# A change to a kernel

A Trainium2 kernel in Tile. Each change is traced through the code before it is run; then its result is given, and at the end why.

## The inputs

From the reference program:

~~~python
D_MODEL = 1024
BATCH = 1
SEQ = 128
DEPTH = 1
DEC_BATCH = 1
DEC_SEQ = 1024
PAST_LEN = 128
GRID_W = 64
D_RNN = 1024
N_LRU_HEADS = 4
LRU_HEAD_DIM = D_RNN // N_LRU_HEADS
LRU_C = 8.0
CONV_W = 4
CONV_LEFT = 2
CONV_RIGHT = 1
D_FNET = 512
N_FNET_GROUPS = 8
FNET_GROUP_DIM = D_FNET // N_FNET_GROUPS
N_IN = 2 * D_RNN + D_FNET + 2 * D_MODEL
D_FF = ((8 * D_MODEL + 3 * 256 - 1) // (3 * 256)) * 256
EPS = 1e-6
kernel_name = "hybrid_rglru_fnet_diffusion_step"
_drawn_inputs = setup_inputs
def setup_inputs(seed: int = 0) -> dict:
    key = jax.random.key(seed)
    ks = jax.random.split(key, 26)
    f32 = jnp.float32
    nrm = lambda k, s, sc: jax.random.normal(k, s, f32) * sc
    u = jax.random.uniform(ks[15], (DEPTH, 2, D_RNN), f32, minval=0.9, maxval=0.999)
    a0 = u ** (1.0 / LRU_C)
    lru_lambda = jnp.log(a0) - jnp.log1p(-a0)
    return {
        "x_prompt": nrm(ks[0], (BATCH, SEQ, D_MODEL), 1.0),
        "x_sample": nrm(ks[1], (DEC_BATCH, DEC_SEQ, D_MODEL), 1.0),
        "state_lru": nrm(ks[2], (DEC_BATCH, DEPTH, 2, D_RNN), 0.5),
        "c": nrm(ks[3], (DEC_BATCH, D_MODEL), 1.0),
        "c_ctx": nrm(ks[4], (D_MODEL,), 1.0),
        "norm1_g": 1.0 + nrm(ks[5], (DEPTH, D_MODEL), 0.02),
        "norm2_g": 1.0 + nrm(ks[6], (DEPTH, D_MODEL), 0.02),
        "ada_w": nrm(ks[7], (DEPTH, D_MODEL, 6 * D_MODEL), 0.02),
        "ada_b": nrm(ks[8], (DEPTH, 6 * D_MODEL), 0.02),
        "w_in": nrm(ks[9], (DEPTH, D_MODEL, N_IN), D_MODEL ** -0.5),
        "b_in": nrm(ks[10], (DEPTH, N_IN), 0.02),
        "conv_w": nrm(ks[11], (DEPTH, CONV_W, D_RNN), CONV_W ** -0.5),
        "conv_b": nrm(ks[12], (DEPTH, D_RNN), 0.02),
        "lru_wa": nrm(ks[13], (DEPTH, 2, N_LRU_HEADS, LRU_HEAD_DIM, LRU_HEAD_DIM), LRU_HEAD_DIM ** -0.5),
        "lru_ba": nrm(ks[14], (DEPTH, 2, D_RNN), 0.02),
        "lru_wx": nrm(ks[16], (DEPTH, 2, N_LRU_HEADS, LRU_HEAD_DIM, LRU_HEAD_DIM), LRU_HEAD_DIM ** -0.5),
        "lru_bx": nrm(ks[17], (DEPTH, 2, D_RNN), 0.02),
        "lru_lambda": lru_lambda,
        "w_lru_out": nrm(ks[18], (DEPTH, D_RNN, D_MODEL), D_RNN ** -0.5),
        "w_fnet_out": nrm(ks[19], (DEPTH, D_FNET, D_MODEL), D_FNET ** -0.5),
        "w_out": nrm(ks[20], (DEPTH, D_MODEL, D_MODEL), D_MODEL ** -0.5),
        "ffn_w_in": nrm(ks[21], (DEPTH, D_MODEL, 2 * D_FF), D_MODEL ** -0.5),
        "ffn_w_out": nrm(ks[22], (DEPTH, D_FF, D_MODEL), D_FF ** -0.5),
        "final_g": 1.0 + nrm(ks[23], (D_MODEL,), 0.02),
    }
def setup_inputs(seed=0):
    import zlib
    import numpy as np
    out = dict(_drawn_inputs(seed))
    spreads = {}
    factors = {'norm1_g': 4.608, 'norm2_g': 7.801, 'lru_ba': 8.0, 'lru_bx': 7.469, 'final_g': 2.907}
    for name, (base, spread) in spreads.items():
        noise = np.random.default_rng([zlib.crc32(name.encode()), seed]).standard_normal(out[name].shape)
        drawn = base * np.exp(spread * noise) if base else spread * noise
        out[name] = __import__('jax').numpy.asarray(drawn.astype(out[name].dtype))
    for name, factor in factors.items():
        out[name] = (out[name] * factor).astype(out[name].dtype)
    return out
~~~

## The kernel

This version passes the check below. Parts that the changes do not touch are left out, as marked.

~~~python
import math
import sys
from contextlib import ExitStack
import numpy as np
import concourse.bass as bass
import concourse.tile as tile
from concourse import mybir
from concourse._compat import with_exitstack
F32 = mybir.dt.float32
F32R = mybir.dt.float32r
AF = mybir.ActivationFunctionType
ALU = mybir.AluOpType
PSUM = bass.MemoryType.PSUM
DRAM = bass.MemoryType.DRAM
P = 128
D = 1024
KD = D // P
LAT = 1024
CTX = 128
T = LAT + CTX
CH = T // 3
NF = 9 * 64 + CTX
FF = 2816
NJ = FF // P
GRPS = [[0, 1]] + [list(range(s, s + 4)) for s in range(2, NJ, 4)]
EPS = 1e-6
NT = 33
DBG = False
MARGIN = 2.0
_VECS = [("n1g", 8), ("n2g", 8), ("fg", 8), ("b_in", 36), ("cw", 32), ("cb", 8), ("ba", 16), ("bx", 16),
         ("lam", 16), ("st", 16), ("ada_b", 48), ("c", 16)]
VOFF, NV = {}, 0
for _n, _w in _VECS:
    VOFF[_n] = NV
    NV += _w
def v3(ap):
    return ap.rearrange("p (c n) -> p c n", c=3)
class Step:
    def __init__(self, t, pe, post=None, pieces=(), pre=None, before=None, quiet=False):
        self.t, self.pe, self.post, self.pieces, self.pre, self.before = t, pe, post, list(pieces), pre, before
        self.quiet = quiet
        self.cap = 3 - max(1, len(self.pieces))
@with_exitstack
def kernel_body(ctx: ExitStack, tc: tile.TileContext, xT, vecs, cbc, bfb, ada1, ada2, w_in, w_xf, gatew,
                         w_lru, w_fnet, w_out, w_uv, w_ff, w_ff2, dftc, dftx, identd, y_out, st_out):
    nc = tc.nc
    nc_v, nc_a, nc_p, nc_t, nc_s = nc.vector, nc.scalar, nc.gpsimd, nc.tensor, nc.sync
    cst = ctx.enter_context(tc.tile_pool(name="cst", bufs=1))
    wraw = ctx.enter_context(tc.tile_pool(name="wraw", bufs=3))
    whl = ctx.enter_context(tc.tile_pool(name="whl", bufs=3))
    lp = ctx.enter_context(tc.tile_pool(name="lp", bufs=4))
    tp = ctx.enter_context(tc.tile_pool(name="tp", bufs=NT))
    sm = ctx.enter_context(tc.tile_pool(name="sm", bufs=2))
    psz = ctx.enter_context(tc.tile_pool(name="psz", bufs=2, space=PSUM))
    psa = ctx.enter_context(tc.tile_pool(name="psa", bufs=2, space=PSUM))
    dr = ctx.enter_context(tc.tile_pool(name="dr", bufs=1, space=DRAM))
    ctx.enter_context(tc.manual_schedule())
    held = []
    def live():
        held[:] = [t for t in held if sys.getrefcount(t) > 3]
        return len(held)
    def TT(name, dt=F32, shape=(P, T)):
        t = tp.tile(list(shape), dt, name=name, tag="T")
        held.append(t)
        return t
    def LL(name, shape=(P, T)):
        return lp.tile(list(shape), F32, name=name, tag="L")
    def Z(name="z"):
        return psz.tile([P, 3, 512], F32, name=name, tag="z")
    def A(name="a"):
        return psa.tile([P, 512], F32, name=name, tag="a")
    gelu_d = dr.tile([KD, P, T], F32, name="gelu_d")
    p_d = dr.tile([KD, P, T], F32, name="p_d")
    sga_d = dr.tile([KD, P, T], F32, name="sga_d")
    sgb_d = dr.tile([KD, P, T], F32, name="sgb_d")
    gbob_d = dr.tile([KD, P, T], F32, name="gbob_d")
    vec = cst.tile([P, NV], F32, name="vec")
    nc_s.dma_start(vec[:], vecs)
    ident = cst.tile([P, P], F32, name="ident")
    nc_s.dma_start(ident[:], identd)
    adaw = {}
    def ada_load(q):
        adaw[q] = []
        for k in range(0, KD, 2):
            t = TT(f"ada{q}_{k}", shape=(P, 2, 512))
            nc_s.dma_start(t[:], ada1[q, k // 2])
            adaw[q].append(t)
# ... lines 88 to 93 left out
    def V(name, i=0, n=1):
        return vec[:, VOFF[name] + i:VOFF[name] + i + n]
    ones = cst.tile([P, P], F32, name="ones")
    nc_v.memset(ones, 1.0)
    omean = cst.tile([P, 2], F32, name="omean")
    nc_v.memset(omean, 1.0 / D)
    epst = cst.tile([P, 1], F32, name="epst")
    nc_v.memset(epst, EPS)
    stt = cst.tile([P, 16], F32, name="stt")
    s1 = cst.tile([P, 2, 8], F32, name="s1")
    b1 = cst.tile([P, 2, 8], F32, name="b1")
    mod1 = cst.tile([P, 2, 2, 2], F32, name="mod1")
    mods = cst.tile([P, 4, 2, 8], F32, name="mods")
    s2 = cst.tile([P, 2, 8], F32, name="s2")
    spn = cst.tile([P, 16], F32, name="spn")
    spp = cst.tile([P, 16], F32, name="spp")
    csil = cst.tile([P, 16], F32, name="csil")
# ... lines 111 to 113 left out
    state = {"dma": 0, "prep": 0}
    raws, hls = {}, {}
    def piece_dma(i):
        src = pieces[i]
        r = wraw.tile([P, 1024], F32, name="wr", tag="wr")
        nc_s.dma_start(r[:], src)
        raws[i] = r
    cost = {"A": 0.0, "D": 0.0}
    def piece_prep(i):
        r = raws.pop(i)
        h = whl.tile([P, 2, 1024], F32R, name="hl", tag="hl")
        nc_a.copy(h[:, 0], r)
        (nc_p if i in on_pool else nc_v).tensor_sub(h[:, 1], r, h[:, 0].bitcast(F32))
        hls[i] = h
        cost["A"] += 1.1
        cost["D"] += 1.25
    def advance(dma_to, prep_to):
        prep_to = min(prep_to, len(pieces))
        dma_to = min(dma_to, len(pieces))
        while state["prep"] < prep_to:
            if state["dma"] <= state["prep"]:
                piece_dma(state["dma"])
                state["dma"] += 1
            piece_prep(state["prep"])
            state["prep"] += 1
        while state["dma"] < dma_to:
            piece_dma(state["dma"])
            state["dma"] += 1
    def mm3(ps, hl, wk, ks, xhi, xlo, first, last):
        for k in ks:
            whi = hl[:, 0, wk(k) * P:(wk(k) + 1) * P]
            wlo = hl[:, 1, wk(k) * P:(wk(k) + 1) * P]
            passes = ((whi, xhi[k]), (whi, xlo[k]), (wlo, xhi[k]))
            for i, (w, xx) in enumerate(passes):
                for c in range(3):
                    nc_t.matmul(ps[:, c, :CH], w, xx[:, c * CH:(c + 1) * CH],
                                start=(k == first and i == 0), stop=(k == last and i == 2))
    def split(src, hi, lo, eng=None):
        (eng or nc_v.tensor_copy)(hi, src)
        nc_v.tensor_sub(lo, src, hi.bitcast(F32))
    def stat_sum(acc, lo, hi):
        n = (hi - lo) // P
        st = A("st")
        for t in range(n):
            nc_t.matmul(st[:, 2 * t:2 * t + 2], acc[:, lo + t * P:lo + t * P + P], omean[:], start=True, stop=True)
        r = sm.tile([P, 18], F32, name="r", tag="r")
        nc_a.activation(r[:, :2 * n], st[:, :2 * n], AF.Sqrt, bias=epst[:])
        rr = sm.tile([P, 18], F32, name="rr", tag="rr")
        nc_v.reciprocal(rr[:, :2 * n], r[:, :2 * n])
        return rr
    def stat_bcast(rr, dst):
        for t, o in enumerate(dst):
            dg = sm.tile([P, P], F32, name="dg", tag="dg", bufs=4)
            if t % 3 == 2:
                nc_a.mul(dg, ident, rr[:, 2 * t:2 * t + 1])
            else:
                nc_v.tensor_scalar(dg, ident, rr[:, 2 * t:2 * t + 1], None, op0=ALU.mult)
            nc_t.matmul(o, ones[:], dg[:], start=True, stop=True)
    acc = LL("acc")
    nc_a.activation(acc, x[0], AF.Square)
    for k in range(1, KD):
        sq = LL("sq")
        nc_a.activation(sq, x[k], AF.Square)
        nc_v.tensor_add(acc, acc, sq)
    def softplus():
        sp = LL("sp", (P, 144))
        lam = V("lam", 0, 16)
        nl = sp[:, 0:16]
        nc_v.tensor_scalar(nl, lam, -1.0, None, op0=ALU.mult)
        na = sp[:, 16:32]
        nc_v.tensor_tensor(na, nl, lam, op=ALU.min)
        ey = sp[:, 32:48]
        nc_a.activation(ey, na, AF.Exp)
        e2 = sp[:, 48:64]
        nc_v.tensor_scalar(e2, ey, 2.0, None, op0=ALU.add)
        e2r = sp[:, 64:80]
        nc_v.reciprocal(e2r, e2)
        zz = sp[:, 80:96]
        nc_v.tensor_mul(zz, ey, e2r)
        z2 = sp[:, 96:112]
        nc_v.tensor_mul(z2, zz, zz)
        ser = sp[:, 112:128]
        nc_v.memset(ser, 1.0 / 19.0)
        for n in range(17, 0, -2):
            nc_v.tensor_mul(ser, ser, z2)
            nc_v.tensor_scalar(ser, ser, 1.0 / n, None, op0=ALU.add)
        nc_v.tensor_mul(ser, ser, zz)
        pm = sp[:, 128:144]
        nc_v.tensor_scalar(pm, nl, 0.0, None, op0=ALU.max)
        nc_v.scalar_tensor_tensor(spp, ser, 2.0, pm, op0=ALU.mult, op1=ALU.add)
        nc_v.tensor_scalar(spn, spp, -8.0, None, op0=ALU.mult)
        nc_v.tensor_scalar(spp, spp, 8.0, None, op0=ALU.mult)
    hhi, hlo = [None] * KD, [None] * KD
    def ada_quarter(q):
        ps = A("adaps")
        for k in range(KD):
            nc_t.matmul(ps[:2, :], csil[:, 2 * k:2 * k + 2], adaw[q][k // 2][:, k % 2, :],
                        start=(k == 0), stop=(k == KD - 1))
        del adaw[q]
        row = LL("row", (P, 512))
        nc_a.copy(row[:2, :], ps[:2, :])
        return row
    def ada_cols(q, row):
        tr = A("tr")
        for i in range(4):
            nc_t.matmul(tr[:, 2 * i:2 * i + 2], row[:2, i * P:(i + 1) * P], ident[:2, :2], start=True, stop=True)
        trv = tr[:, :8].rearrange("p (s k v) -> p s v k", s=2, k=2)
        ks = slice(2 * q, 2 * q + 2)
        for v in range(2):
            nc_v.tensor_add(b1[:, v, ks], trv[:, 0, v, :], V("ada_b", 2 * q, 2))
            nc_v.scalar_tensor_tensor(s1[:, v, ks], trv[:, 1, v, :], 1.0, V("ada_b", 8 + 2 * q, 2),
                                      op0=ALU.add, op1=ALU.add)
            nc_v.tensor_mul(s1[:, v, ks], s1[:, v, ks], V("n1g", 2 * q, 2))
    def make_h(k):
        nc_a.activation(x[k][:, :LAT], x[k][:, :LAT], AF.Identity, bias=b1[:, 0, k:k + 1], scale=s1[:, 0, k:k + 1])
        nc_a.activation(x[k][:, LAT:], x[k][:, LAT:], AF.Identity, bias=b1[:, 1, k:k + 1], scale=s1[:, 1, k:k + 1])
        hhi[k] = TT(f"hhi{k}", F32R)
        hlo[k] = TT(f"hlo{k}", F32R)
        split(x[k], hhi[k], hlo[k], nc_a.copy)
    bg = []
    def drain(n=0):
        while len(bg) > n:
            bg.pop(0)[0]()
    def zpost_sigmoid_spill(dst, bi):
        def post(ps, m):
            s = TT("sg")
            nc_a.activation(v3(s[:]), ps[:, :, :CH], AF.Sigmoid, bias=V("b_in", bi + m))
            nc_p.dma_start(dst[m], s[:])
            cost["A"] += 1.3
        return post
    def zstep(piece, post, m, hi=None, lo=None, free=False):
        box = {}
        def pe(hl):
            ps = Z()
            box["ps"] = ps
            mm3(ps, hl[0], lambda k: k, range(KD), hi or hhi, lo or hlo, 0, KD - 1)
            if free:
                (hi or hhi).clear()
                (lo or hlo).clear()
        return Step(11.75, pe, lambda: post(box["ps"], m), [piece])
    def yr_post(ps, m):
        s = TT("gel")
        nc_a.activation(v3(s[:]), ps[:, :, :CH], AF.Gelu_apprx_tanh, bias=V("b_in", 8 + m))
        nc_p.dma_start(gelu_d[m], s[:])
        cost["A"] += 1.3
    env = {}
    def ada_dot(w, out):
        for v in range(2):
            nc_v.scalar_tensor_tensor(env["j"], w, 1.0, env["c"][v], op0=ALU.mult, op1=ALU.mult,
                                      accum_out=out[:, v:v + 1])
    def ada_tail_load(part2):
        if part2:
            env["h"] = []
            for k in range(6, 8):
                for part in range(2):
                    t = TT(f"adah{k}{part}", shape=(P, 1024))
                    nc_s.dma_start(t[:], ada2[part, k])
                    env["h"].append(t)
            return
        env["c"] = [TT(f"cb{v}", shape=(P, 1024)) for v in range(2)]
        for v in range(2):
            nc_s.dma_start(env["c"][v][:], cbc[v:v + 1, :].to_broadcast([P, 1024]))
        env["j"] = TT("junk", shape=(P, 1024))
    def ada_tail(k):
        for part in range(2):
            ada_dot(env["h"].pop(0), mod1[:, part, :, k - 6])
        for v in range(2):
            nc_v.tensor_add(b1[:, v, k:k + 1], mod1[:, 0, v, k - 6:k - 5], V("ada_b", k))
            nc_v.scalar_tensor_tensor(s1[:, v, k:k + 1], mod1[:, 1, v, k - 6:k - 5], 1.0, V("ada_b", 8 + k),
                                      op0=ALU.add, op1=ALU.add)
            nc_v.tensor_mul(s1[:, v, k:k + 1], s1[:, v, k:k + 1], V("n1g", k))
    def ada_tasks():
        def load(n):
            t = LL("adar", (P, 1024))
            nc_s.dma_start(t[:], ada2[2 + n // 8, n % 8])
            env[n] = t
        def start():
            load(0)
            load(1)
        def dot(n):
            if n + 2 < 32:
                load(n + 2)
            ada_dot(env[n], mods[:, n // 8, :, n % 8])
            del env[n]
# ... lines 298 to 330 left out
    def gate_steps(b):
# ... lines 332 to 334 left out
        for g in range(4):
            def pe(hl, g=g):
                ps = Z()
                box["ps"] = ps
                if g == 0:
                    box["hl"] = hl[0]
                mm3(ps, box["hl"], lambda k, g=g: 2 * g + k - 2 * hd, (2 * hd, 2 * hd + 1), xchi, xclo,
                    2 * hd, 2 * hd + 1)
            def post(g=g):
                t = TT(f"g{b}_{g}")
                d = g // 2
                nc_a.activation(v3(t[:]), box["ps"][:, :, :CH], AF.Sigmoid,
                                bias=V("ba" if g % 2 == 0 else "bx", 8 * d + b))
                box["g", g] = t
                cost["A"] += 1.3
                if g == 3:
                    bg.extend(lru_tasks(b, box))
                    if b % 2 == 1:
                        for q in (b - 1, b):
                            del xchi[q], xclo[q]
# ... lines 355 to 359 left out
        a, sq = [None, None], [None, None]
        e = {}
        def f_load():
            e["gel"] = LL("gelr")
            nc_s.dma_start(e["gel"][:], gelu_d[b])
        def f_exp(d):
            a[d] = TT(f"a{b}{d}")
            nc_a.activation(a[d], r[d], AF.Exp, scale=spn[:, 8 * d + b:8 * d + b + 1])
        def f_tanh(d):
            nc_a.activation(r[d], r[d], AF.Tanh, scale=spp[:, 8 * d + b:8 * d + b + 1])
        def f_ix(d):
            nc_v.tensor_mul(gi[d], gi[d], xc[b])
        def f_sq(d):
            sq[d] = TT(f"sq{b}{d}")
            nc_a.activation(sq[d], a[d], AF.Square)
        def f_m2(d):
            nc_v.scalar_tensor_tensor(r[d], sq[d], 1.0, r[d], op0=ALU.add, op1=ALU.mult)
        def f_sqrt(d):
            nc_a.activation(r[d], r[d], AF.Sqrt)
# ... lines 379 to 386 left out
                def rv(t, lo, hi):
                    return t[:, lo:hi][:, ::-1]
# ... lines 389 to 393 left out
        def f_rec():
            nc_v.tensor_add(sq[0], sq[0], sq[1])
# ... lines 396 to 412 left out
    F = {}
# ... lines 414 to 421 left out
    def xf_step(hf):
        box = {}
        def pe(hl):
            zs = [Z(), Z()]
            box["zs"] = zs
            for t in range(9):
                ps = zs[t // 6][:, (t % 6) // 2, (t % 2) * 256:(t % 2) * 256 + 256]
                for k in range(KD):
                    hl_k = hl[k // 4]
                    rh = hl_k[:, 0, (k % 4) * 256:(k % 4) * 256 + 256]
                    rl = hl_k[:, 1, (k % 4) * 256:(k % 4) * 256 + 256]
                    def tok(h):
                        if t == 8:
                            return h[:, LAT:]
                        return h[:, t:LAT:8]
                    nc_t.matmul(ps, tok(hhi[k]), rh, start=(k == 0), stop=False)
                    nc_t.matmul(ps, tok(hhi[k]), rl, start=False, stop=False)
                    nc_t.matmul(ps, tok(hlo[k]), rh, start=False, stop=(k == KD - 1))
        def post():
            xs = [TT(f"X{hf}{q}", shape=(P, 4, 256)) for q in range(3)]
            fx["X", hf] = xs
            bias = fx["dx"][:, None, 256 + 256 * hf:512 + 256 * hf]
            for t in range(0, 9, 2):
                n = 2 if t < 8 else 1
                z = box["zs"][t // 6][:, (t % 6) // 2, :n * 256].rearrange("p (a b) -> p a b", a=n)
                nc_v.tensor_add(xs[t // 4][:, t % 4:t % 4 + n, :], z, bias.to_broadcast([P, n, 256]))
            cost["D"] += 3.5
            box.clear()
        return Step(23.5, pe, post, [w_xf[hf, 0], w_xf[hf, 1]], before=xf_before if hf == 0 else None)
    def dft_a(ct):
        def pe(hl):
            X = fx["X", ct // 2]
            c0 = (ct % 2) * P
            u = TT("u", shape=(P, 2, 72, 8))
            uv = u.rearrange("p c n i -> p c i n")
            for q in range(4):
                ps = A()
                for e in range(2):
                    i = 2 * q + e
                    nc_t.matmul(ps[:, e * 144:(e + 1) * 144], X[i // 4][:, i % 4, c0:c0 + P],
                                fx["dc"][:, 0:144], start=True, stop=True)
                pv = ps[:, :288].rearrange("p (e c n) -> p c e n", e=2, c=2)
                nc_a.copy(uv[:, 0, 2 * q:2 * q + 2, :], pv[:, 0])
                nc_v.tensor_copy(uv[:, 1, 2 * q:2 * q + 2, :], pv[:, 1])
            fx["U", ct] = u
            uc = TT("uc", shape=(P, 256))
            ps = A()
            nc_t.matmul(ps[:, :256], X[2][:, 0, c0:c0 + P], fx["dx"][:, 0:256], start=True, stop=True)
            nc_v.tensor_copy(uc, ps[:, :256])
            fx["Uc", ct] = uc
            if ct % 2 == 1:
                del fx["X", ct // 2]
            cost["A"] += 2.0
            cost["D"] += 2.4
        return Step(2.6, pe)
    def dft_b(ct):
        def pe(hl):
            u = fx.pop(("U", ct)).rearrange("p c n i -> p c (n i)")
            va = TT("va", shape=(P, 4, 256))
            vb = TT("vb", shape=(P, 256))
            dc = fx["dc"]
            for q in range(3):
                ps = A()
                n = 2 if q < 2 else 1
                m = P if q < 2 else 64
                for e in range(n):
                    j = 2 * q + e
                    o = ps[:m, e * 256:(e + 1) * 256]
                    nc_t.matmul(o, u[:, 0, P * j:P * j + m], dc[:, 144:400], start=True, stop=False)
                    nc_t.matmul(o, u[:, 1, P * j:P * j + m], dc[:, 400:656], start=False, stop=True)
                if q < 2:
                    (nc_a.copy if q else nc_v.tensor_copy)(va[:, 2 * q:2 * q + 2, :],
                                                           ps[:].rearrange("p (e n) -> p e n", e=2))
                else:
                    nc_v.tensor_copy(vb[:m, :], ps[:m, :256])
            fx["V", ct] = (va, vb)
            cost["A"] += 0.7
            cost["D"] += 1.1
        return Step(4.3, pe)
    def dft_c(ct):
        def pe(hl):
            va, vb = fx.pop(("V", ct))
            uc = fx.pop(("Uc", ct))
            f = TT(f"F{ct}", shape=(P, NF))
            F[ct] = f
            dc = fx["dc"]
            ps = A()
            for e in range(4):
                o = ps[:, e * P:(e + 1) * P]
                nc_t.matmul(o, va[:, e, 0:P], dc[:, 656:784], start=True, stop=False)
                nc_t.matmul(o, va[:, e, P:256], dc[:, 784:912], start=False, stop=True)
            nc_a.copy(f[:, 0:512], ps)
            ps = A()
            o = ps[:, :64]
            nc_t.matmul(o, vb[:64, 0:P], dc[:64, 656:720], start=True, stop=False)
            nc_t.matmul(o, vb[:64, P:256], dc[:64, 784:848], start=False, stop=True)
            o = ps[:, 64:192]
            nc_t.matmul(o, dc[:, 144:272], uc[:, 0:P], start=True, stop=False)
            nc_t.matmul(o, dc[:, 400:528], uc[:, P:256], start=False, stop=True)
            nc_v.tensor_copy(f[:, 512:NF], ps[:, :192])
            cost["A"] += 0.7
            cost["D"] += 0.4
# ... lines 524 to 533 left out
    def load_l(key, src):
        t = LL("ld")
        nc_s.dma_start(t[:], src)
        lbox[key] = t
    def ob_step(m):
        box = {}
        def pe(hl):
            ps = Z()
            box["ps"] = ps
            for k in range(4):
                w = [[hl[0][:, e, (4 * r + k) * P:(4 * r + k + 1) * P] for e in range(2)] for r in range(2)]
                for r, c, lo, n in ((0, 0, 0, 352), (0, 1, 352, 352), (1, 2, 64, 448)):
                    for i, (we, x_) in enumerate(((0, fhi), (0, flo), (1, fhi))):
                        nc_t.matmul(ps[:, c, :n], w[r][we], x_[k][:, lo:lo + n],
                                    start=(k == 0 and i == 0), stop=(k == 3 and i == 2))
        def post():
            g = TT("gbob")
            s = lbox.pop(("sgb", m))
            ps = box["ps"]
            nc_v.tensor_mul(g[:, 0:352], ps[:, 0, :352], s[:, 0:352])
            nc_v.tensor_mul(g[:, 352:576], ps[:, 1, :224], s[:, 352:576])
            nc_v.tensor_mul(g[:, LAT:], ps[:, 1, 224:352], s[:, LAT:])
            def rows(t):
                return t[:, 576:LAT].rearrange("p (r w) -> p r w", w=64)[:, ::-1, :]
            pv = ps[:, 2, :448].rearrange("p (r w) -> p r w", w=64)
            nc_v.tensor_mul(rows(g)[:, :, 63:0:-1], pv[:, :, 1:64], rows(s)[:, :, 63:0:-1])
            nc_v.tensor_mul(rows(g)[:, :, 0:1], pv[:, :, 0:1], rows(s)[:, :, 0:1])
            nc_p.dma_start(gbob_d[m], g[:])
            cost["D"] += 2.2
            if m == KD - 1:
                fhi.clear()
                flo.clear()
        return Step(5.9, pe, post, [w_fnet[m]], pre=lambda: load_l(("sgb", m), sgb_d[m]))
    phi, plo = [None] * KD, [None] * KD
    def p_tasks():
        def f(k):
            t = LL("pl")
            nc_s.dma_start(t[:], p_d[k])
            lbox["p", k] = t
# ... lines 573 to 580 left out
        def __init__(self):
            self.c = [None] * 3
        def __getitem__(self, key):
            c = key[1].start // CH
            return self.c[c]
    mhi, mlo = [Packed() for _ in range(KD)], [Packed() for _ in range(KD)]
    unit = {"a": [None, 3], "b": [None, 3]}
    def unit_new(c):
        u = unit["b" if c == 2 else "a"]
        if u[1] == 3:
            u[0], u[1] = TT("mx", F32R, (P, 3, CH)), 0
        u[1] += 1
        return u[0][:, u[1] - 1, :]
    def oa_post(ps, m):
# ... lines 595 to 598 left out
        for c in range(3):
            sc = s[:, c * CH:(c + 1) * CH]
            mhi[m].c[c] = unit_new(c)
            nc_a.copy(mhi[m].c[c], sc)
# ... lines 603 to 605 left out
        cost["A"] += 1.4
    x2 = [None] * KD
    acc2 = {}
    def resid(dst, ps, gq, m, src, lo, hi):
        e = min(hi, LAT)
        nc_v.scalar_tensor_tensor(dst[:, lo:e], ps[:, :e - lo], mods[:, gq, 0, m:m + 1], src[:, lo:e],
                                  op0=ALU.mult, op1=ALU.add)
        if e < hi:
            nc_v.scalar_tensor_tensor(dst[:, e:hi], ps[:, e - lo:hi - lo], mods[:, gq, 1, m:m + 1], src[:, e:hi],
                                      op0=ALU.mult, op1=ALU.add)
    def resid2(dst, ps, gq, m, src):
        nc_v.scalar_tensor_tensor(dst[:, :768].rearrange("p (c n) -> p c n", c=2), ps[:, 0:2, :CH],
                                  mods[:, gq, 0, m:m + 1], src[:, :768].rearrange("p (c n) -> p c n", c=2),
                                  op0=ALU.mult, op1=ALU.add)
    def accum_sq(m, lo, hi, add, new=None):
        if lo not in acc2:
            if "a" not in acc2:
                acc2["a"] = LL("acc2")
            acc2[lo] = True
            nc_a.activation(acc2["a"][:, lo:hi], x2[m][:, lo:hi], AF.Square)
        else:
            s = (new or LL)("sq2", shape=(P, hi - lo))
            nc_a.activation(s, x2[m][:, lo:hi], AF.Square)
            add(acc2["a"][:, lo:hi], acc2["a"][:, lo:hi], s)
    def mm_chunks(ps, hl, ks, xhi, xlo, cs, bank):
        for k in ks:
            whi = hl[:, 0, k * P:(k + 1) * P]
            wlo = hl[:, 1, k * P:(k + 1) * P]
            for i, (w, xx) in enumerate(((whi, xhi[k]), (whi, xlo[k]), (wlo, xhi[k]))):
                for c in cs:
                    nc_t.matmul(bank(ps, c), w, xx[:, c * CH:(c + 1) * CH],
                                start=(k == 0 and i == 0), stop=(k == KD - 1 and i == 2))
    def wo_step(m, second):
        box = {}
        def pe(hl):
            if not second:
                box["ps"] = Z()
                mm_chunks(box["ps"], hl[0], range(KD), mhi, mlo, (0, 1), lambda ps, c: ps[:, c, :CH])
                if m >= 5:
                    lbox["wo", m] = hl[0]
            else:
                box["ps"] = A()
                w = lbox.pop(("wo", m)) if m >= 5 else hl[0]
                mm_chunks(box["ps"], w, range(KD), mhi, mlo, (2,), lambda ps, c: ps[:, :CH])
            if m == (4 if second else KD - 1):
                for k in range(KD):
                    for c in ((2,) if second else (0, 1)):
                        mhi[k].c[c] = mlo[k].c[c] = None
                unit["b" if second else "a"][0] = None
        def post():
            src = lbox.pop(("x", m, second))
            if not second:
                x2[m] = TT(f"x2_{m}")
                resid2(x2[m], box["ps"], 0, m, src)
                accum_sq(m, 0, 768, nc_v.tensor_add)
                cost["D"] += 1.9
                cost["A"] += 0.9
            else:
                nc_v.scalar_tensor_tensor(x2[m][:, 768:LAT], box["ps"][:, :256], mods[:, 0, 0, m:m + 1],
                                          src[:, :256], op0=ALU.mult, op1=ALU.add)
                nc_v.scalar_tensor_tensor(x2[m][:, LAT:], box["ps"][:, 256:CH], mods[:, 0, 1, m:m + 1],
                                          src[:, 256:CH], op0=ALU.mult, op1=ALU.add)
                accum_sq(m, 768, T, nc_p.tensor_add)
                cost["D"] += 0.7
                cost["A"] += 0.6
        def pre():
            n = CH if second else 768
            t = LL("ld", (P, n))
            nc_s.dma_start(t[:], xT[m][:, 768:] if second else xT[m][:, :768])
            lbox["x", m, second] = t
        return Step(3.95 if second else 7.85, pe, post, [] if second and m >= 5 else [w_out[m]], pre=pre)
    h2hi, h2lo = [None] * KD, [None] * KD
    nb = {}
    def norm2_sum(lo, hi):
        nb["rr"] = stat_sum(acc2["a"], lo, hi)
    def norm2_bcast01():
        z = Z("bc")
        nb["bc"] = z
        stat_bcast(nb["rr"], [z[:, t // 3, (t % 3) * P:(t % 3 + 1) * P] for t in range(6)])
    def norm2_bcast2():
        a = A("bc")
        nb["bc"] = a
        stat_bcast(nb["rr"], [a[:, t * P:(t + 1) * P] for t in range(3)])
    def two(ap):
        return ap.rearrange("p (c n) -> p c n", c=2)
    def norm2_tasks01():
        ts = {}
        def f(k):
            h2hi[k] = TT(f"h2hi{k}", F32R)
            h2lo[k] = TT(f"h2lo{k}", F32R)
            ts[k] = LL("n2t", (P, 768))
            nc_v.scalar_tensor_tensor(two(ts[k][:]), two(x2[k][:, :768]), s2[:, 0, k:k + 1],
                                      nb["bc"][:, 0:2, :CH], op0=ALU.mult, op1=ALU.mult)
            nc_a.activation(h2hi[k][:, :768], ts[k], AF.Identity, bias=mods[:, 1, 0, k:k + 1])
        def g(k):
            if k == 0:
                f(0)
            if k + 1 < KD:
                f(k + 1)
            nc_v.scalar_tensor_tensor(h2lo[k][:, :768], ts.pop(k), mods[:, 1, 0, k:k + 1],
                                      h2hi[k][:, :768].bitcast(F32), op0=ALU.add, op1=ALU.subtract)
        return [((lambda k=k: g(k)), 0.9, 2.0) for k in range(KD)]
    def norm2_all2():
        ts = {}
        parts = ((0, 768, LAT), (1, LAT, T))
        def f(k):
            ts[k] = LL("n2t", (P, CH))
            for v, lo, hi in parts:
                o = slice(lo - 768, hi - 768)
                nc_v.scalar_tensor_tensor(ts[k][:, o], x2[k][:, lo:hi], s2[:, v, k:k + 1], nb["bc"][:, o],
                                          op0=ALU.mult, op1=ALU.mult)
                nc_a.activation(h2hi[k][:, lo:hi], ts[k][:, o], AF.Identity, bias=mods[:, 1, v, k:k + 1])
        f(0)
        for k in range(KD):
            if k + 1 < KD:
                f(k + 1)
            t = ts.pop(k)
            for v, lo, hi in parts:
                nc_v.scalar_tensor_tensor(h2lo[k][:, lo:hi], t[:, lo - 768:hi - 768], mods[:, 1, v, k:k + 1],
                                          h2hi[k][:, lo:hi].bitcast(F32), op0=ALU.add, op1=ALU.subtract)
    shi, slo = {}, {}
    fbox = {}
    def u_post(ps, j):
        s = LL("sil")
        nc_a.activation(v3(s[:]), ps[:, :, :CH], AF.Silu)
        fbox["u", j] = s
        cost["A"] += 1.3
    def v_post(ps, j):
        s = fbox["u", j]
        nc_v.tensor_mul(v3(s[:]), ps[:, :, :CH], v3(s[:]))
        cost["D"] += 1.4
    def s_split(j):
        shi[j] = TT("shi", F32R)
        slo[j] = TT("slo", F32R)
        split(fbox.pop(("u", j)), shi[j], slo[j])
        cost["D"] += 2.1
    def fo_step(gi, m, split_after):
        js = GRPS[gi]
        n = len(js)
        per = 8 // n
        box = {}
        def pe(hl):
            ps = Z()
            box["ps"] = ps
            if m % per == 0:
                fbox["w"] = hl[0]
            mm3(ps, fbox["w"], lambda j: (m % per) * n + j - js[0], js, shi, slo, js[0], js[-1])
        def post():
            resid2(x2[m], box["ps"], 3, m, x2[m])
            resid(x2[m], box["ps"][:, 2, :], 3, m, x2[m], 768, T)
            cost["D"] += 1.6
            if m == KD - 1:
                for j in js:
                    del shi[j], slo[j]
                if split_after is not None:
                    s_split(split_after)
        return Step(1.47 * n, pe, post, [w_ff[gi - 1, m // 2] if n == 4 else w_ff2[m // 4]] if m % per == 0 else [])
    SPANS = ((640, T), (0, CH), (CH, 640))
    def last_step(si, ms):
        lo, hi = SPANS[si]
        js = GRPS[-1]
        box = {}
        def pe(hl):
            if hl:
                fbox["w"] = [(t[:, 0], t[:, 1]) for t in hl]
                r = wraw.tile([P, 1024], F32, name="wr", tag="wr")
                nc_s.dma_start(r[:], w_ff[len(GRPS) - 2, 3])
                wh, wl = TT("wh", F32R, (P, 1024)), TT("wl", F32R, (P, 1024))
                split(r, wh, wl, nc_a.copy)
                fbox["w"].append((wh, wl))
            ps = Z()
            box["ps"] = ps
            for b, m in enumerate(ms):
                w = fbox["w"][m // 2]
                for j in js:
                    o = (m % 2) * 4 + j - js[0]
                    whi, wlo = w[0][:, o * P:(o + 1) * P], w[1][:, o * P:(o + 1) * P]
                    for i, (ww, xx) in enumerate(((whi, shi[j]), (whi, slo[j]), (wlo, shi[j]))):
                        nc_t.matmul(ps[:, b, :hi - lo], ww, xx[:, lo:hi], start=(j == js[0] and i == 0),
                                    stop=(j == js[-1] and i == 2))
        def post():
            for b, m in enumerate(ms):
                resid(x2[m], box["ps"][:, b, :], 3, m, x2[m], lo, hi)
                accum_sq(m, lo, hi, nc_p.tensor_add, TT)
        return Step(0.0, pe, post, [w_ff[len(GRPS) - 2, q] for q in range(3)] if si == 0 and ms[0] == 0 else [])
    def final_bcast(si):
        lo, hi = SPANS[si]
        a = A("bc")
        nb["bc"] = a
        stat_bcast(nb["rr"], [a[:, t * P:(t + 1) * P] for t in range((hi - lo) // P)])
    def final_out(si):
        lo, hi = SPANS[si]
        for k in range(KD):
            t = TT("yt", shape=(P, hi - lo))
            nc_v.scalar_tensor_tensor(t, x2[k][:, lo:hi], V("fg", k), nb["bc"][:, :hi - lo], op0=ALU.mult,
                                      op1=ALU.mult)
            nc_s.dma_start(y_out[k][:, lo:hi], t[:])
    steps = []
    for m in range(KD):
        steps.append(zstep(w_in[8 + m], yr_post, m))
    gbp = zpost_sigmoid_spill(sgb_d, 28)
    gap = zpost_sigmoid_spill(sga_d, 20)
    gs = [zstep(w_in[28 + m], gbp, m) for m in range(KD)] + [zstep(w_in[20 + m], gap, m, free=m == KD - 1) for m in range(KD)]
    def g():
        return gs.pop(0)
    steps += [g(), g()]
    for hd in range(4):
        steps.append(zstep(w_in[2 * hd], xr_post, 2 * hd))
        steps.append(zstep(w_in[2 * hd + 1], xr_post, 2 * hd + 1))
        steps.append(g())
        steps.extend(gate_steps(2 * hd))
        steps.append(g())
        steps.extend(gate_steps(2 * hd + 1))
    steps += [g(), g()]
    steps += [xf_step(0), dft_a(0), xf_step(1), dft_b(0), dft_a(1), g(), dft_c(0), dft_b(1), dft_a(2), g(),
              dft_c(1), dft_b(2), dft_a(3), dft_c(2), dft_b(3), g(), dft_c(3)]
    gs[0].before = f_split
    steps += gs
    ob = [ob_step(m) for m in range(KD)]
    ob[0].before = lambda: bg.extend(p_tasks())
    steps += ob
    oa = []
    for m in range(KD):
        s = zstep(w_lru[m], oa_post, m, phi, plo, m == KD - 1)
        s.pre = lambda m=m: (load_l(("sga", m), sga_d[m]), load_l(("gbob", m), gbob_d[m]))
        oa.append(s)
    oa[0].before = drain
    steps += oa
    wo1 = [wo_step(m, False) for m in range(KD)]
    wo1[6].cap, wo1[7].cap = 1, 0
    steps += wo1
    wo2 = [wo_step(m, True) for m in (7, 6, 5, 0, 1, 2, 3, 4)]
    wo2[0].cap, wo2[1].cap = 0, 1
    wo2[1].before = lambda: norm2_sum(0, 768)
    wo2[2].before = lambda: (norm2_bcast01(), bg.extend(norm2_tasks01()))
    for q, n in ((3, 6), (4, 4), (5, 2), (6, 1), (7, 0)):
        wo2[q].before = lambda n=n: drain(n)
    for q in wo2:
        q.quiet = True
    steps += wo2
    uvs = []
    for j in range(NJ):
        uvs.append([zstep(w_uv[j], u_post, j, h2hi, h2lo), zstep(w_uv[NJ + j], v_post, j, h2hi, h2lo)])
    uv0 = {}
    def uv0_pe(hl):
        drain()
        bank = lambda ps, c: ps[:, c, :CH]
        zu, zv = Z(), Z()
        mm_chunks(zu, hl[0], range(0, 4), h2hi, h2lo, (0, 1), bank)
        norm2_sum(768, T)
        mm_chunks(zu, hl[0], range(4, 8), h2hi, h2lo, (0, 1), bank)
        norm2_bcast2()
# ... lines 858 to 862 left out
    def uv0_post():
        zu, zv = uv0.pop("z")
        u_post(zu, 0)
        v_post(zv, 0)
        s_split(0)
# ... lines 868 to 870 left out
    def add_uv(j, defer):
        u, v = uvs[j]
        if not defer:
            p0 = v.post
            v.post = lambda: (p0(), s_split(j))
        steps.extend([u, v])
        done_uv.add(j)
    for gi, js in enumerate(GRPS):
        for j in js:
            if j not in done_uv:
                add_uv(j, False)
        nxt = GRPS[gi + 1][0] if gi + 1 < len(GRPS) else None
        if nxt is not None:
            add_uv(nxt, True)
        if nxt is not None:
            for m in range(KD):
                steps.append(fo_step(gi, m, nxt))
            continue
        for si in range(3):
            ss = [last_step(si, ms) for ms in ((0, 1, 2), (3, 4, 5), (6, 7))]
            if si == 0:
                ss[0].before = acc2.clear
            else:
                ss[1].before = lambda si=si: norm2_sum(*SPANS[si - 1])
                ss[2].before = lambda si=si: final_bcast(si - 1)
                p2 = ss[2].post
                ss[2].post = lambda si=si, p2=p2: (p2(), final_out(si - 1))
            steps += ss
    ends = []
    for s in steps:
        if s in wo2:
            on_pool.update(range(len(pieces), len(pieces) + len(s.pieces)))
        pieces.extend(s.pieces)
        ends.append(len(pieces))
    advance(2, 0)
    ada_load(1)
    ada_tail_load(0)
    ada_load(2)
    ada_tail_load(1)
    advance(3, 0)
    row = ada_quarter(0)
    ada_cols(0, row)
    advance(3, 2)
    rr = stat_sum(acc, 0, T)
    bcz = Z("bc")
    stat_bcast(rr, [bcz[:, t // 3, (t % 3) * P:(t % 3 + 1) * P] for t in range(9)])
    for k in range(KD):
        nc_v.tensor_mul(v3(x[k][:]), v3(x[k][:]), bcz[:, :, :CH])
    make_h(0)
    make_h(1)
    row = ada_quarter(1)
    ada_cols(1, row)
    hl01 = [hls[0], hls[1]]
    zz01 = [None, None]
    def two_blocks(ks):
        for k in ks:
            for q in range(2):
                if zz01[q] is None:
                    zz01[q] = Z()
                mm3(zz01[q], hl01[q], lambda k: k, [k], hhi, hlo, 0, KD - 1)
    for v in range(2):
        nc_a.activation(env["c"][v], env["c"][v], AF.Silu)
    make_h(2)
    make_h(3)
    row = ada_quarter(2)
    two_blocks([0, 1])
    ada_tail(6)
    ada_cols(2, row)
    two_blocks([2, 3])
    make_h(4)
    make_h(5)
    ada_tail(7)
    two_blocks([4, 5])
    make_h(6)
    make_h(7)
    for q in range(2):
        mm3(zz01[q], hl01[q], lambda k: k, [6, 7], hhi, hlo, 0, KD - 1)
    x.clear()
    del hls[0], hls[1], hl01, row
    yr_post(zz01[0], 0)
    yr_post(zz01[1], 1)
    bg.append((softplus, 0, 5.0))
    bg.extend(ada_tasks())
    tP = 0.0
    cost["A"] = cost["D"] = 0.0
    nprev = 0
    for i in range(2, len(steps)):
        s = steps[i]
        if s.before is not None:
            s.before()
        if i + 1 < len(steps) and steps[i + 1].pre is not None and not getattr(steps[i + 1], "pd", False):
            steps[i + 1].pd = True
            steps[i + 1].pre()
        prep_to = ends[i] + s.cap
        advance(prep_to + 2, prep_to)
        hl = [hls[q] for q in range(ends[i] - len(s.pieces), ends[i])]
        s.pe(hl)
        for q in list(hls):
            if q < ends[i]:
                del hls[q]
        del hl
        cost["A"] = max(cost["A"], tP)
        cost["D"] = max(cost["D"], tP)
        tP += s.t
        while bg and ((not s.quiet and max(cost["A"], cost["D"]) < tP - MARGIN) or live() > NT - 4):
            f, ca, cd = bg.pop(0)
            f()
            cost["A"] += ca
            cost["D"] += cd
        cost["A"] = max(cost["A"], tP)
        cost["D"] = max(cost["D"], tP)
        if s.post is not None:
            s.post()
        if DBG:
            print(i, s.t, round(tP), round(cost["A"]), round(cost["D"]), len(bg), live())
        steps[i] = None
    nc_p.dma_start(st_out, stt[:])
    norm2_sum(*SPANS[2])
    final_bcast(2)
    final_out(2)
def _dft(n):
    j = np.arange(n)
    th = 2.0 * np.pi * ((j[:, None] * j[None, :]) % n) / n
    return np.cos(th), -np.sin(th)
def _consts():
    c16, s16 = _dft(16)
    c64, s64 = _dft(64)
    c128, s128 = _dft(128)
    i8 = np.eye(8)
# ... lines 1000 to 1005 left out
    return dftc, dftx, np.eye(P, dtype=np.float32)
def _blocks(w):
    k, n = w.shape
    return w.reshape(k // P, P, n // P, P).transpose(2, 1, 0, 3).reshape(n // P, P, k)
def _cols(v):
    v = np.asarray(v).reshape(-1, P)
    return v.T
def kernel(**inputs):
# ... lines 1014 to 1025 left out
        c2.reshape(2, KD, P).transpose(2, 1, 0).reshape(P, 16)], axis=1)
# ... lines 1027 to 1045 left out
    }
    nc = _bacc.Bacc("TRN2", target_bir_lowering=False, num_devices=1)
    arrays, args = {}, []
    for name, a in arrs.items():
        a = np.ascontiguousarray(a)
        arrays[f"in_{name}_dram"] = a
        args.append(nc.dram_tensor(f"in_{name}_dram", a.shape, _mybir.dt.from_np(a.dtype), kind="ExternalInput").ap())
    for i, shape in enumerate([(KD, P, T), (P, 16)]):
        args.append(nc.dram_tensor(f"out_{i}_dram", shape, F32, kind="ExternalOutput").ap())
# ... lines 1055 to 1058 left out
    y = np.ascontiguousarray(yT.T)
    st = r.results[0]["out_1_dram"].reshape(P, 2, KD).transpose(1, 2, 0).reshape(1, 1, 2, D)
    return (y[LAT:].reshape(1, CTX, D), y[:LAT].reshape(1, LAT, D), np.ascontiguousarray(st))
~~~

## The check

Each version is built for the chip and then run in the instruction-level simulator with its race detector on. The run must end, and the outputs must be finite and agree with the reference within bounds. A version can fail by a data race, a semaphore race, a deadlock, NaN or inf, wrong values, a read of memory that it has not written, or a refusal by the build. The simulator fills memory that was never written with NaN and refuses most reads of bytes that still belong to an earlier tile. Tile gives a tile its slot at its first write; tiles of one tag take their slots in the order in which the code first writes them, while other ready work may be reordered; a deadlock over slots is found when the kernel is built. The race detector takes semaphore waits and drains, with what follows from them, as order. Queue order serves between TensorE's matmuls and transposes, except in the row-tile case below; on another engine it does not order a compute instruction's write after an earlier compute instruction's read, whatever the distance. It also counts as data races, when nothing orders them, two engines on one PSUM bank and 32-partition quadrant, reads included; two matmuls from different row tiles of one tiling mode into one bank and quadrant; and two Pool instructions in which different Q7 cores both read or both write the same 16 partitions, the cores being counted from each operand's start partition. A wait on an engine's compute instruction covers its earlier compute instructions. Most reads of SBUF or PSUM bytes last written under another tensor's name are refused, padding included.

## Change 1, to the kernel above

~~~diff
--- before.py
+++ after.py
@@ -26,7 +26,7 @@
 EPS = 1e-6
 NT = 33
 DBG = False
-MARGIN = 2.0
+MARGIN = 3.5
 _VECS = [("n1g", 8), ("n2g", 8), ("fg", 8), ("b_in", 36), ("cw", 32), ("cb", 8), ("ba", 16), ("bx", 16),
          ("lam", 16), ("st", 16), ("ada_b", 48), ("c", 16)]
 VOFF, NV = {}, 0
@@ -151,16 +151,19 @@
     def split(src, hi, lo, eng=None):
         (eng or nc_v.tensor_copy)(hi, src)
         nc_v.tensor_sub(lo, src, hi.bitcast(F32))
-    def stat_sum(acc, lo, hi):
-        n = (hi - lo) // P
+    def stat_mean(acc, lo, hi):
         st = A("st")
-        for t in range(n):
+        for t in range((hi - lo) // P):
             nc_t.matmul(st[:, 2 * t:2 * t + 2], acc[:, lo + t * P:lo + t * P + P], omean[:], start=True, stop=True)
+        return st
+    def stat_rsqrt(st, n):
         r = sm.tile([P, 18], F32, name="r", tag="r")
         nc_a.activation(r[:, :2 * n], st[:, :2 * n], AF.Sqrt, bias=epst[:])
         rr = sm.tile([P, 18], F32, name="rr", tag="rr")
         nc_v.reciprocal(rr[:, :2 * n], r[:, :2 * n])
         return rr
+    def stat_sum(acc, lo, hi):
+        return stat_rsqrt(stat_mean(acc, lo, hi), (hi - lo) // P)
     def stat_bcast(rr, dst):
         for t, o in enumerate(dst):
             dg = sm.tile([P, P], F32, name="dg", tag="dg", bufs=4)
@@ -169,12 +172,6 @@
             else:
                 nc_v.tensor_scalar(dg, ident, rr[:, 2 * t:2 * t + 1], None, op0=ALU.mult)
             nc_t.matmul(o, ones[:], dg[:], start=True, stop=True)
-    acc = LL("acc")
-    nc_a.activation(acc, x[0], AF.Square)
-    for k in range(1, KD):
-        sq = LL("sq")
-        nc_a.activation(sq, x[k], AF.Square)
-        nc_v.tensor_add(acc, acc, sq)
     def softplus():
         sp = LL("sp", (P, 144))
         lam = V("lam", 0, 16)
@@ -204,11 +201,13 @@
         nc_v.tensor_scalar(spn, spp, -8.0, None, op0=ALU.mult)
         nc_v.tensor_scalar(spp, spp, 8.0, None, op0=ALU.mult)
     hhi, hlo = [None] * KD, [None] * KD
-    def ada_quarter(q):
-        ps = A("adaps")
-        for k in range(KD):
+    def ada_mm(q, ks, ps=None):
+        ps = A("adaps") if ps is None else ps
+        for k in ks:
             nc_t.matmul(ps[:2, :], csil[:, 2 * k:2 * k + 2], adaw[q][k // 2][:, k % 2, :],
                         start=(k == 0), stop=(k == KD - 1))
+        return ps
+    def ada_row(q, ps):
         del adaw[q]
         row = LL("row", (P, 512))
         nc_a.copy(row[:2, :], ps[:2, :])
@@ -665,7 +664,7 @@
                                           src[:, :256], op0=ALU.mult, op1=ALU.add)
                 nc_v.scalar_tensor_tensor(x2[m][:, LAT:], box["ps"][:, 256:CH], mods[:, 0, 1, m:m + 1],
                                           src[:, 256:CH], op0=ALU.mult, op1=ALU.add)
-                accum_sq(m, 768, T, nc_p.tensor_add)
+                accum_sq(m, 768, T, nc_v.tensor_add if m == 4 else nc_p.tensor_add)
                 cost["D"] += 0.7
                 cost["A"] += 0.6
         def pre():
@@ -693,7 +692,7 @@
         def f(k):
             h2hi[k] = TT(f"h2hi{k}", F32R)
             h2lo[k] = TT(f"h2lo{k}", F32R)
-            ts[k] = LL("n2t", (P, 768))
+            ts[k] = TT("n2t", shape=(P, 768))
             nc_v.scalar_tensor_tensor(two(ts[k][:]), two(x2[k][:, :768]), s2[:, 0, k:k + 1],
                                       nb["bc"][:, 0:2, :CH], op0=ALU.mult, op1=ALU.mult)
             nc_a.activation(h2hi[k][:, :768], ts[k], AF.Identity, bias=mods[:, 1, 0, k:k + 1])
@@ -709,7 +708,7 @@
         ts = {}
         parts = ((0, 768, LAT), (1, LAT, T))
         def f(k):
-            ts[k] = LL("n2t", (P, CH))
+            ts[k] = TT("n2t", shape=(P, CH))
             for v, lo, hi in parts:
                 o = slice(lo - 768, hi - 768)
                 nc_v.scalar_tensor_tensor(ts[k][:, o], x2[k][:, lo:hi], s2[:, v, k:k + 1], nb["bc"][:, o],
@@ -775,9 +774,11 @@
                 fbox["w"].append((wh, wl))
             ps = Z()
             box["ps"] = ps
-            for b, m in enumerate(ms):
-                w = fbox["w"][m // 2]
-                for j in js:
+            order = [(j, b, m) for j in js for b, m in enumerate(ms)]
+            if si > 0:
+                order = [(j, b, m) for b, m in enumerate(ms) for j in js]
+            for j, b, m in order:
+                    w = fbox["w"][m // 2]
                     o = (m % 2) * 4 + j - js[0]
                     whi, wlo = w[0][:, o * P:(o + 1) * P], w[1][:, o * P:(o + 1) * P]
                     for i, (ww, xx) in enumerate(((whi, shi[j]), (whi, slo[j]), (wlo, shi[j]))):
@@ -786,18 +787,20 @@
         def post():
             for b, m in enumerate(ms):
                 resid(x2[m], box["ps"][:, b, :], 3, m, x2[m], lo, hi)
-                accum_sq(m, lo, hi, nc_p.tensor_add, TT)
+            for m in ms:
+                accum_sq(m, lo, hi, nc_v.tensor_add if si == 2 and m > 5 else nc_p.tensor_add, TT)
         return Step(0.0, pe, post, [w_ff[len(GRPS) - 2, q] for q in range(3)] if si == 0 and ms[0] == 0 else [])
     def final_bcast(si):
         lo, hi = SPANS[si]
         a = A("bc")
         nb["bc"] = a
         stat_bcast(nb["rr"], [a[:, t * P:(t + 1) * P] for t in range((hi - lo) // P)])
-    def final_out(si):
+    def final_out(si, ks=range(KD), bc=None):
         lo, hi = SPANS[si]
-        for k in range(KD):
+        bc = nb["bc"] if bc is None else bc
+        for k in ks:
             t = TT("yt", shape=(P, hi - lo))
-            nc_v.scalar_tensor_tensor(t, x2[k][:, lo:hi], V("fg", k), nb["bc"][:, :hi - lo], op0=ALU.mult,
+            nc_v.scalar_tensor_tensor(t, x2[k][:, lo:hi], V("fg", k), bc[:, :hi - lo], op0=ALU.mult,
                                       op1=ALU.mult)
             nc_s.dma_start(y_out[k][:, lo:hi], t[:])
     steps = []
@@ -837,8 +840,8 @@
     wo2 = [wo_step(m, True) for m in (7, 6, 5, 0, 1, 2, 3, 4)]
     wo2[0].cap, wo2[1].cap = 0, 1
     wo2[1].before = lambda: norm2_sum(0, 768)
-    wo2[2].before = lambda: (norm2_bcast01(), bg.extend(norm2_tasks01()))
-    for q, n in ((3, 6), (4, 4), (5, 2), (6, 1), (7, 0)):
+    wo2[2].before = lambda: (norm2_bcast01(), bg.extend(norm2_tasks01()), drain(6))
+    for q, n in ((3, 4), (4, 3), (5, 2), (6, 1), (7, 0)):
         wo2[q].before = lambda n=n: drain(n)
     for q in wo2:
         q.quiet = True
@@ -892,9 +895,9 @@
                 ss[0].before = acc2.clear
             else:
                 ss[1].before = lambda si=si: norm2_sum(*SPANS[si - 1])
-                ss[2].before = lambda si=si: final_bcast(si - 1)
-                p2 = ss[2].post
-                ss[2].post = lambda si=si, p2=p2: (p2(), final_out(si - 1))
+                p1 = ss[1].pe
+                ss[1].pe = lambda hl, si=si, p1=p1: (p1(hl), final_bcast(si - 1))
+                ss[2].before = lambda si=si: final_out(si - 1, range(KD) if si == 1 else range(3))
             steps += ss
     ends = []
     for s in steps:
@@ -908,19 +911,23 @@
     ada_load(2)
     ada_tail_load(1)
     advance(3, 0)
-    row = ada_quarter(0)
-    ada_cols(0, row)
+    acc = LL("acc")
+    nc_a.activation(acc, x[0], AF.Square)
+    for k in range(1, KD):
+        if k == 4:
+            row = ada_row(0, ada_mm(0, range(KD)))
+            ada_cols(0, row)
+        sq = LL("sq")
+        nc_a.activation(sq, x[k], AF.Square)
+        nc_v.tensor_add(acc, acc, sq)
+    st = stat_mean(acc, 0, T)
     advance(3, 2)
-    rr = stat_sum(acc, 0, T)
+    rr = stat_rsqrt(st, 9)
     bcz = Z("bc")
     stat_bcast(rr, [bcz[:, t // 3, (t % 3) * P:(t % 3 + 1) * P] for t in range(9)])
-    for k in range(KD):
-        nc_v.tensor_mul(v3(x[k][:]), v3(x[k][:]), bcz[:, :, :CH])
-    make_h(0)
-    make_h(1)
-    row = ada_quarter(1)
-    ada_cols(1, row)
-    hl01 = [hls[0], hls[1]]
+    def xn(*ks):
+        for k in ks:
+            nc_v.tensor_mul(v3(x[k][:]), v3(x[k][:]), bcz[:, :, :CH])
     zz01 = [None, None]
     def two_blocks(ks):
         for k in ks:
@@ -928,14 +935,24 @@
                 if zz01[q] is None:
                     zz01[q] = Z()
                 mm3(zz01[q], hl01[q], lambda k: k, [k], hhi, hlo, 0, KD - 1)
+    xn(0, 1, 2, 3)
+    make_h(0)
+    xn(4)
+    make_h(1)
+    xn(5)
+    row = ada_row(1, ada_mm(1, range(KD)))
+    ada_cols(1, row)
+    xn(6, 7)
+    hl01 = [hls[0], hls[1]]
+    make_h(2)
+    row = ada_row(2, ada_mm(2, range(KD)))
     for v in range(2):
         nc_a.activation(env["c"][v], env["c"][v], AF.Silu)
-    make_h(2)
     make_h(3)
-    row = ada_quarter(2)
-    two_blocks([0, 1])
+    two_blocks([0])
+    ada_cols(2, row)
+    two_blocks([1])
     ada_tail(6)
-    ada_cols(2, row)
     two_blocks([2, 3])
     make_h(4)
     make_h(5)
@@ -947,6 +964,7 @@
         mm3(zz01[q], hl01[q], lambda k: k, [6, 7], hhi, hlo, 0, KD - 1)
     x.clear()
     del hls[0], hls[1], hl01, row
+    advance(5, 3)
     yr_post(zz01[0], 0)
     yr_post(zz01[1], 1)
     bg.append((softplus, 0, 5.0))
@@ -956,13 +974,13 @@
     nprev = 0
     for i in range(2, len(steps)):
         s = steps[i]
-        if s.before is not None:
-            s.before()
         if i + 1 < len(steps) and steps[i + 1].pre is not None and not getattr(steps[i + 1], "pd", False):
             steps[i + 1].pd = True
             steps[i + 1].pre()
         prep_to = ends[i] + s.cap
         advance(prep_to + 2, prep_to)
+        if s.before is not None:
+            s.before()
         hl = [hls[q] for q in range(ends[i] - len(s.pieces), ends[i])]
         s.pe(hl)
         for q in list(hls):
@@ -985,7 +1003,10 @@
             print(i, s.t, round(tP), round(cost["A"]), round(cost["D"]), len(bg), live())
         steps[i] = None
     nc_p.dma_start(st_out, stt[:])
-    norm2_sum(*SPANS[2])
+    bc = nb["bc"]
+    st = stat_mean(acc2["a"], *SPANS[2])
+    final_out(1, range(3, KD), bc)
+    nb["rr"] = stat_rsqrt(st, 2)
     final_bcast(2)
     final_out(2)
 def _dft(n):
~~~

### Trace

**Step 1. Hunks in order.**
- `MARGIN` 2.0 → 3.5: threshold at which the main loop starts tasks from `bg`.
- `stat_sum` split into `stat_mean` (tag "a" PSUM tile) and `stat_rsqrt` (`sm` tiles).
- The `acc`/`sq` loop (tag "L") moves to after the loads.
- `ada_quarter` becomes `ada_mm` plus `ada_row`.
- `accum_sq` for m == 4 and for the last span's m > 5 moves from Pool to Vector.
- `n2t` moves from tag "L" (4 slots) to tag "T" (33 slots).
- `last_step` matmul order for span 0; squares after all residuals.
- `final_out` takes `ks` and `bc`; the callbacks around it move.
- wo2 drains become 6, 4, 3, 2, 1, 0.
- Prologue reordered; `advance(5, 3)` added.
- Main loop: `s.before()` moves after the next step's `pre()` and after `advance`.
- Tail: `final_out(1, range(3, KD), bc)` between mean and rsqrt.

**Step 2. Prologue, tags "L", "a", "z".** `acc` holds one L slot and `sq` rotates through the others. At k == 4 `row` takes one and `ada_cols(0, row)` consumes it before the next `sq`. At most `acc`, `row` and unfinished `sq` tiles overlap, and every reader precedes the next allocation that needs it. On "z", `bcz` is last read in `xn(6, 7)`, which stands before `two_blocks([0])` makes two new Z tiles; two slots suffice. On "a", `st` and the `adaps`/`tr` tiles come in sequence, each read before a third is written. `make_h(0)` and `make_h(1)` read `s1`, `b1` for k = 0, 1, which `ada_cols(0, row)` wrote; k = 2, 3 follow `ada_cols(1, row)`; k = 4, 5 follow `ada_cols(2, row)`; k = 6, 7 follow `ada_tail(6)` and `ada_tail(7)`. `hl01` is taken after `advance(3, 2)`. Closed.

**Step 3. `n2t` in tag "T".** Do 33 slots hold it? In wo2, x2 has 8 tiles and the "b" units 6 (16 parts, three to a tile). At `f(7)`: h2hi 8, written h2lo 6, `ts` 2, total 30. Then `h2lo[6]` makes 31. It fits. The move also relieves tag "L", where `acc2`, two `ld` tiles and `sq2` already make 4.

**Step 4. `last_step`, tail.** For span 0 the order is j outer, b inner; each b is its own bank `ps[:, b, ...]`, and start is set only at `j == js[0] and i == 0`, so one group is open per bank. As the Trainium skill puts it, a clearing matmul clears the written-bits of its own 2 KiB bank in the quadrants written, so the other banks' sums survive. At the tail, `bc` and `st` hold both "a" slots; `final_out(1, ..., bc)` and `stat_rsqrt` finish their reads before `final_bcast(2)` takes one. No failure there.

**Step 5. The moved `before`, one by one.** Which `before` allocates from a tag that `pre` also fills?
- `wo2[...]`: norm2 tasks now use "T"; `pre` uses "L". No clash.
- `ss[...]`: no `pre`.
- `xf_before`, `f_split`: bodies not fully shown; not guessed.
- `ob[0].before`: only extends `bg`.
- `oa[0].before = drain`: runs whatever is left of `p_tasks`, whose printed load is `t = LL("pl")` followed by `nc_s.dma_start(t[:], p_d[k])`. Tag "L", the same as `load_l`.

**Step 6. L slots at oa[0].** In the iteration of ob[7], `steps[i + 1].pre()` runs oa[0]'s `pre`: `load_l(("sga", 0), ...)` and `load_l(("gbob", 0), ...)`, two L tiles kept in `lbox` for oa[0]'s post. In the iteration of oa[0], the new order first runs oa[1]'s `pre`: sga 1 and gbob 1, two more. That is 4 of the 4 slots of `lp` (`bufs=4`). Only then comes `drain`. Formerly `drain` came when two were held, leaving two for "pl". The `sga`/`gbob` 0 tiles are consumed by `oa_post` (partly left out), called in `s.post()` after `s.pe(hl)`. So any task in `bg` that calls `LL("pl")` here asks for a slot that frees only after oa[0]'s matmuls, which need `phi`, `plo`. The question is whether `bg` is empty by then.

**Step 7. How many tasks run during the ob steps.** Each has t = 5.9 and one piece. `cap = 3 - 1 = 2`, and `ends[i]` rises by one per step, so each step prepares exactly one piece: cost A += 1.1, D += 1.25. The post adds D 2.2.

Middle trip, measured from the tP at step start: costs were raised to at least 0 before the post, then the post gave D = 2.2, then `advance` gives D = 3.45. tP becomes 5.9. The test is `max(cost["A"], cost["D"]) < tP - MARGIN`.
- Old: 3.45 < 3.9, true: one task or more per step.
- New: 3.45 < 2.4, false: no task.

Afterwards cost is raised to 5.9 and the same repeats for ob[1] to ob[7].

First trip, ob[0]: the preceding step is the last `gap` zstep, with post A 1.3; prep makes A 2.4, D 1.25. The test is 2.4 < 2.4, a rounding matter; if true, a task that adds any A or D cost large enough ends the loop.

**Step 8. The other trigger, `live() > NT - 4`.** It needs more than 29 live T tiles. During ob the `hhi`/`hlo` lists were cleared by the last gap step (`free=m == KD - 1`), leaving the split F tiles (`fhi`, `flo`, 4 + 4), short-lived `gbob`, and at most a few phi/plo tiles. Well below 29, so it does not fire. `quiet` is false but irrelevant since the cost test fails. No ob step beyond the first has a `before`.

Thus most or all of `p_tasks` sits in `bg` when oa[0] begins. The list's exact count and costs are partly left out, but `phi`, `plo` have KD = 8 entries, and the printed loader takes one k at a time.

**Step 9. Following it through.** At oa[0]: L holds sga0, gbob0, sga1, gbob1. `drain` issues a "pl" load for some k. Its first write needs an L slot; tiles of one tag are written in code order; the four holders are released after the posts of oa[0] and oa[1], which depend on matmuls that read `phi[k]`, which depend on this load. The cycle is closed. Even if ob[0] ran one task, with one or two "pl" tiles loaded early, later k still need new loads beyond the free slots. The schedule is fixed by `tc.manual_schedule()` and the code's order, so no reordering helps.

**Step 10. Remaining places.** Swapping Pool for Vector adds on `acc2` keeps the operands in SBUF and legal; their order is generated by dependency. `advance(5, 3)` uses the third `whl` slot, with the earlier two released by their last matmuls.

**Step 11. Weighing.** The raised `MARGIN` leaves `p_tasks` undone, and the moved `before` puts their L loads behind four held L tiles. This is met while the kernel is built, before any value can be compared. The remaining doubt lies in the unseen parts of `p_tasks` and `oa_post`, for instance task costs small enough that all run at ob[0]. The forecast is a deadlock over the slots of tag "L".

Verdict before the run: it deadlocks (chance of passing: 10 in 100).

### Result

The version deadlocked.

~~~text
DeadlockException: Deadlock detected!
Tile pl_5364 (needed by I-5365, InstDMACopy from kernel.py::570) is waiting for a slot of tag 'L' of pool 'lp' (bufs=4); all of that tag's slots are held by ld_5302, ld_5304, ld_5355, ld_5357.
If the tiles on a line above must be live at the same time, raise bufs= for their tag or give some of them another tag.
  line 1076, in kernel: with _tile.TileContext(nc) as tc:
~~~

## Trying a fix

Steps 6 and 9 found it. ld_5302 and ld_5304 are sga 0 and gbob 0; ld_5355 and ld_5357 are sga 1 and gbob 1. They fill the bufs=4 of tag 'L' before pl_5364 and I-5365. The drain must precede oa[1]'s loads.

~~~diff
--- before.py
+++ after.py
@@ -833,5 +833,6 @@
         s.pre = lambda m=m: (load_l(("sga", m), sga_d[m]), load_l(("gbob", m), gbob_d[m]))
         oa.append(s)
-    oa[0].before = drain
+    oa1_pre = oa[1].pre
+    oa[1].pre = lambda: (drain(), oa1_pre())
     steps += oa
     wo1 = [wo_step(m, False) for m in range(KD)]
~~~

The main loop calls oa[1].pre in oa[0]'s iteration, before oa[0].pe, so drain again meets two held L tiles and leaves two slots for pl. The other moved callbacks keep their new place. The risk is a left-out task that needs three L tiles at once, now that more tasks reach drain, or a later slot fault in wo2 hidden by this one; both look unlikely. Chance of passing: 84 in 100.

The patched version passed the check.

The pass bears out that draining ahead of `oa[1]`'s loads leaves enough L slots. "The drain must precede oa[1]'s loads" is too strong: the message also offers more `bufs` or another tag. The patch cures the fault for the check, keeping the change except the place of this one `drain`, which again comes before that step's `advance`. `MARGIN = 3.5` passes in this schedule; the patched version was not run on a chip.

## Why change 1 failed

The deciding rule comes from the message and from how Tile gives slots: a tile's first write waits for a free slot of its tag, so a load cannot be ordered behind tiles that hold every slot of its tag and whose last readers need that load. Before the change, `s.before()` ran ahead of the next step's `pre()`, so `drain` met one `load_l` pair and had two L slots. The larger `MARGIN` likely left more tasks to `drain`; the moved `before` took away their slots.

On a chip. The build stops while the instructions are being ordered, so no program exists and nothing reaches a chip.

The trace in hindsight. The forecast was right, and steps 6 to 9 decided it: the slots held at `oa[0]`, then 3.45 against a bound that fell from 3.9 to 2.4. Steps 8 and 9 rested on left-out parts of `p_tasks` and `oa_post`; the message settles that a "pl" tile was still unloaded with four `ld` tiles held. How many tasks `ob[0]` ran, where 2.4 meets 2.4, is not shown. The patched version passed with the new margin, so the queue may be long at `oa[0]` if `drain` finds free slots. The prologue, the `n2t` tag and the other moved callbacks stay in it, and no second fault showed.

To carry over. When a callback that drains queued loads is moved behind a prefetch that fills the same tile tag, count the slots held at that point. If a pacing constant changes too, rerun its test by hand for each step that should have emptied the queue.
